# A change to a kernel

A Trainium2 kernel in raw Bass. Each change is traced through the code before it is run; then its result is given, and at the end why.

## The inputs

From the reference program:

~~~python
D_MODEL = 1024
BATCH = 1
SEQ = 256
DEPTH = 2
EPS = 1e-6
ROPE_THETA = 10000.0
N_BRANCH = 3
LRU_WIDTH = 512
LRU_BLOCKS = 8
LRU_BLOCK = LRU_WIDTH // LRU_BLOCKS
LRU_CONV = 4
LRU_C = 8.0
RET_HEADS = 8
RET_DK = 64
RET_DV = 64
RET_CHUNK = 128
MLA_HEADS = 8
MLA_Q_RANK = 384
MLA_KV_RANK = 256
MLA_NOPE = 64
MLA_ROPE = 32
MLA_V = 64
ATTN_BLOCK = 128
D_FF = 2816
FFN_CONV = 3
IN_SIZES = (LRU_WIDTH, LRU_WIDTH,
            RET_HEADS * RET_DK, RET_HEADS * RET_DK, RET_HEADS * RET_DV, RET_HEADS * RET_DV,
            MLA_Q_RANK, MLA_KV_RANK, MLA_ROPE,
            N_BRANCH * D_MODEL)
N_IN = (2 * LRU_WIDTH + 2 * RET_HEADS * RET_DK + 2 * RET_HEADS * RET_DV
        + MLA_Q_RANK + MLA_KV_RANK + MLA_ROPE + N_BRANCH * D_MODEL)
kernel_name = "hybrid_lru_retention_mla_convglu"
~~~

The reference program's inputs, by name, type and shape:

~~~text
x: float32 [1, 256, 1024]
c: float32 [1, 1024]
positions: int32 [1, 256]
ada_w: float32 [2, 1024, 6144]
ada_b: float32 [2, 6144]
mix_pre_g: float32 [2, 1024]
mix_post_g: float32 [2, 1024]
w_in: float32 [2, 1024, 6816]
lru_conv_w: float32 [2, 4, 512]
lru_conv_b: float32 [2, 512]
lru_wa: float32 [2, 8, 64, 64]
lru_ba: float32 [2, 512]
lru_wx: float32 [2, 8, 64, 64]
lru_bx: float32 [2, 512]
lru_lambda: float32 [2, 512]
lru_wo: float32 [2, 512, 1024]
ret_wo: float32 [2, 512, 1024]
mla_q_norm_g: float32 [2, 384]
mla_w_uq: float32 [2, 384, 768]
mla_kv_norm_g: float32 [2, 256]
mla_w_ukv: float32 [2, 256, 1024]
mla_wo: float32 [2, 512, 1024]
w_out: float32 [2, 1024, 1024]
ffn_pre_g: float32 [2, 1024]
ffn_post_g: float32 [2, 1024]
ffn_w_up: float32 [2, 1024, 5632]
ffn_conv_w: float32 [2, 3, 5632]
ffn_conv_b: float32 [2, 5632]
ffn_w_down: float32 [2, 2816, 1024]
~~~

## The kernel

This version passes the check below. Parts that the changes do not touch are left out, as marked.

~~~python
from contextlib import ExitStack
import numpy as np
import concourse.bass as bass
from concourse import mybir
P = 128
F32 = mybir.dt.float32
F32R = mybir.dt.float32r
I32 = mybir.dt.int32
ACT = mybir.ActivationFunctionType
ALU = mybir.AluOpType
AX_X = mybir.AxisListType.X
EPS = 1e-6
ROPE_THETA = 10000.0
LRU_C = 8.0
RING = 3
# ... lines 16 to 21 left out
    def at(self, l, k):
        return l * self.n + k
def constants(seq):
    f = np.arange(P)
    ident = np.eye(P)
# ... lines 27 to 31 left out
        half = dim // 2
# ... lines 33 to 44 left out
    diag = np.where(np.arange(P)[None, :] <= np.arange(P)[:, None], 0.0, -1e30)
# ... lines 46 to 48 left out
    eps = np.full((P, 1), EPS)
# ... lines 50 to 62 left out
def vectors(inputs):
    L = inputs["ada_b"].shape[0]
# ... lines 65 to 70 left out
def trunk_kernel(nc, A, consts, out):
    L, N_ADA, D = A["ada_rows"].shape
    T = A["x"].shape[1]
    DK = D // P
    TC = T // P
    FF = A["ffn_w_down"].shape[1]
    NFF = FF // P
# ... lines 78 to 81 left out
    QK, KVK = QR // P, KVR // P
    DQK = A["mla_w_uq"].shape[2] // HEADS
    NCONST = consts.shape[1]
# ... lines 85 to 95 left out
    J = {}
    def block(name, src, k, cols):
        J[name] = len(mixer_blocks)
# ... lines 99 to 124 left out
    NM = len(mixer_blocks)
    PAIRS = NFF // 2
    NB = NM + 3 * PAIRS
# ... lines 128 to 136 left out
        before = [b for b in range(j) if SLOT[b] == SLOT[j]]
        return before[-1] if before else max(b for b in range(NB) if SLOT[b] == SLOT[j]) - NB
    ctx = ExitStack()
    with ctx:
        def sb(name, shape, dt=F32):
            return ctx.enter_context(nc.sbuf_tensor(name, shape, dt))
        def sem(name):
            return ctx.enter_context(nc.semaphore(name))
        def sig(name, per_layer):
            return Sig(sem(name), per_layer)
        PS = ctx.enter_context(nc.psum_tensor("banks", [P, 8, 512], F32))
        raw = sb("raw", [P, RING, 2048])
# ... lines 149 to 151 left out
        h32 = sb("h32", [P, DK, T])
        h_hi = sb("h_hi", [P, DK, T], F32R)
        h_lo = sb("h_lo", [P, DK, T], F32R)
        adw = sb("adw", [P, 2, D])
        cbc = sb("cbc", [P, D])
        mraw = sb("mraw", [P, 3 * DK])
        grow = sb("grow", [P, D])
        cst = sb("cst", [P, NCONST])
# ... lines 160 to 162 left out
        mod = sb("mod", [P, 24])
        hscale = sb("hscale", [P, DK])
        gcol = sb("gcol", [P, DK])
        st = sb("st", [P, 16])
        sums, part = sb("sums", [P, 2, TC, 2]), sb("part", [P, 2, TC])
        diag = sb("diag", [P, TC, P])
# ... lines 169 to 173 left out
        AB = sb("AB", [P, 8, T])
        CD = sb("CD", [P, 8, T])
        EF = sb("EF", [P, 8, T])
# ... lines 177 to 187 left out
        pos_i = kr[:].bitcast(I32)
# ... lines 189 to 191 left out
        ident, ones = piece(0), piece(P)
        inv_ret, inv_mla, eps, q_eps, tiny = (piece(2 * P + i, 1) for i in range(5))
# ... lines 194 to 198 left out
        def PC(l, name, i=0, n=1):
            return par[:, l, col[name] + i:col[name] + i + n]
# ... lines 201 to 203 left out
        blk_used = sig("blk_used", NB)
        NT = 3 * DK
        ADA0 = 2 * DK
        c_in, cst_in, pos_in, x_in, vec_in = (sem(n) for n in ("c_in", "cst_in", "pos_in", "x_in", "vec_in"))
# ... lines 208 to 213 stand in the diff
        sp_a, sp_d = sem("sp_act"), sem("sp_dve")
        adw_in = [sem(f"adw_in{i}") for i in range(2)]
        ada_red = sig("ada_red", 2 * NT)
        tick, sp_tick = sem("pool_tick"), sem("sp_tick")
        mod_evac, mod_ready = sig("mod_evac", 2), sig("mod_ready", 2)
# ... lines 219 to 225 stand in the diff
        wbd_in = sig("wbd_in", 64)
        v_ps, v_ev = sig("v_ps", 1), sig("v_ev", 2)
        g_th, g_ev = sig("g_th", 2), sig("g_ev", 2)
# ... lines 229 to 256 left out
        out_done = sem("out_done")
        def ada0_buf(t):
            def half(b, i):
                return b[:, 4 * i:4 * i + 4, :].rearrange("p a b -> p (a b)")
# ... lines 261 to 266 stand in the diff
            eng.wait_ge(blk_used.s, blk_used.at(l, RING + j + 1))
        def gate_bank(m):
            return 4 if m == 0 else (6, 5)[m % 2]
        def block_shape(t, j):
            _, k, cols = mixer_blocks[j]
            return t[:, SLOT[j], 0:k * cols].rearrange("p (k n) -> p k n", k=k)
# ... lines 273 to 291 left out
        def rope_rows(h):
            r = (64 if h % 2 == 0 else 0) + 32 * (h % 4 // 2)
            return slice(r, r + 32)
        def ffn_shape(t, slot, kind):
            k = 2 if kind == "down" else DK
            return t[:, slot, :].rearrange("p (k n) -> p k n", k=k)
        blk = ctx.enter_context(nc.Block())
# ... lines 299 to 319 stand in the diff
                        continue
                    sp.wait_ge(lo_ready.s, lo_ready.at(l, RING + previous(j) + 1))
                    if l == 0 and j in (1, 2):
                        sp.wait_ge(ada0_red, (6, 9)[j - 1])
                    sp.sem_inc(sp_tick, 1)
                    sp.dma_start(block_shape(raw, j), src(l)).then_inc(slot_in(j).s, 16)
                    if j == 4:
                        sp.wait_ge(wbd_zero, 1)
                        for m, name in enumerate(("lru_wa", "lru_wx")):
                            for b in range(2):
                                blockw = A[name][bass.ds(l, 1)].rearrange("a (i b) h k -> (a b) h i k", b=2)[b]
                                sp.dma_start(wbd[64 * b:64 * b + 64, m, :, 64 * b:64 * b + 64], blockw).then_inc(wbd_in.s, 16)
                def up(l, c0, n):
                    return A["ffn_w_up"][bass.ds(l, 1)].rearrange("a (k p) n -> p (a k) n", p=P)[:, :, bass.ds(c0, n)]
                def load(j_wait, slot, kind, src):
                    sp.wait_ge(lo_ready.s, lo_ready.at(l, j_wait))
                    sp.sem_inc(sp_tick, 1)
                    sp.dma_start(ffn_shape(raw, slot, kind), src).then_inc(raw_in[slot].s, 16)
# ... lines 338 to 347 left out
            for n in range(2 * TC):
                c, cols = n // 2, slice(512 * (n % 2), 512 * (n % 2) + 512)
                sp.wait_ge(x_ready.s, x_ready.at(L, n + 1))
# ... lines 351 to 353 left out
        def _(pool):
# ... lines 355 to 371 left out
        def _(act):
# ... lines 373 to 381 left out
            def softplus_exp():
                act.wait_ge(sp_d, 2)
                A_(spt[:, 2], spt[:, 1], ACT.Exp, scale=-1.0).then_inc(sp_a, 1)
# ... lines 385 to 387 left out
            def split_hi(l, j, dst, src):
                act.wait_ge(slot_in(j).s, slot_in(j).at(l, 16 * (NTH[j] + 1)))
                act.wait_ge(blk_used.s, blk_used.at(l, RING + previous(j) + 1))
                A_(dst, src, ACT.Copy).then_inc(hi_ready.s, 1)
            def split_block(l, j):
                if j == J[("c", 2)]:
                    r = block_shape(raw, j)
                    d = w_hi[:, SLOT[j], :].rearrange("p (k n) -> p k n", k=DK)
                    act.wait_ge(slot_in(j).s, slot_in(j).at(l, 16 * (NTH[j] + 1)))
                    act.wait_ge(blk_used.s, blk_used.at(l, RING + previous(j) + 1))
                    A_(d[:, :, 0:P], r[:, :, 0:P], ACT.Copy)
                    A_(d[:, :, P:2 * P].rearrange("p k (q n) -> p k q n", q=4),
                       r[:, :, P:P + 32].unsqueeze(2).to_broadcast([P, DK, 4, 32]), ACT.Copy).then_inc(hi_ready.s, 1)
                elif j == J[("ukv", 0)]:
                    act.wait_ge(slot_in(j).s, slot_in(j).at(l, 16 * (NTH[j] + 1)))
                    act.wait_ge(blk_used.s, blk_used.at(l, RING + previous(j) + 1))
                    for d, r in zip(kv_parts(w_hi, j, True), kv_parts(raw, j, False)):
                        a = A_(d, r, ACT.Copy)
                    a.then_inc(hi_ready.s, 1)
                elif j in (J[("uq", 0)], J[("uq", 1)]):
                    act.wait_ge(slot_in(j).s, slot_in(j).at(l, 16 * (NTH[j] + 1)))
                    act.wait_ge(blk_used.s, blk_used.at(l, RING + previous(j) + 1))
                    for d, r in zip(uq_parts(w_hi, j, True), uq_parts(raw, j, False)):
                        a = A_(d, r, ACT.Copy)
                    a.then_inc(hi_ready.s, 1)
                elif j < NM:
# ... lines 414 to 443 stand in the diff
                    product_done(act, l, NM - 1 if ph == 0 else NB - 1)
                else:
                    act.wait_ge(y_ps.s, y_ps.at(l, 3 * ph + 2 * c + half + 1))
                junk = (CD, AB)[c][:].rearrange("p a b -> p (a b)")[:, 512 * half:512 * half + 512]
                A_(junk, PS[:, 2 * c + half, :], ACT.Square, accum_out=sums[:, 1, c, half:half + 1]).then_inc(p_ss.s, 1)
                act.wait_ge(p_ss.s, p_ss.at(l, 2 * n + half + 1))
                if half == 0:
                    A_(part[:, 1, c:c + 1], sums[:, 1, c, 0:1], ACT.Identity, scale=1.0 / D, bias=eps).then_inc(p_pt.s, 1)
                else:
                    act.wait_ge(p_pt.s, p_pt.at(l, n + 1))
                    A_(st[:, 8 + c:9 + c], sums[:, 1, c, 1:2], ACT.Sqrt, scale=1.0 / D,
                       bias=part[:, 1, c:c + 1]).then_inc(p_sq.s, 1)
            def half_end(l, ph, first):
                post_square(l, ph, 0, 0)
                post_square(l, ph, 0, 1)
                if l == L - 1 and ph == 1:
# ... lines 460 to 494 stand in the diff
                product_done(act, l, J[("v", 1)])
                A_(flat2(CD, 1), PS[:, 3, :], ACT.Copy).then_inc(v_ev.s, 1)
                for j in range(4, 9):
                    split_block(l, j)
                    if l == 0 and j in (4, 8):
                        sines((0, 2)[j // 8])
                for i in range(2):
                    product_done(act, l, J[("lx", i)])
                    for t in (2 * i, 2 * i + 1):
                        a = A_(EF[:, t, :], PS[:, (3, 1)[i], T * (t % 2):T * (t % 2) + T], ACT.Identity,
                               scale=PC(l, "lru_conv_w", 12 + t), bias=PC(l, "lru_conv_b", t))
# ... lines 506 to 509 left out
                def lru_gates(i):
                    for n in (2 * i, 2 * i + 1):
                        act.wait_ge(lr_ps.s, lr_ps.at(l, n + 1))
                        for b in range(2):
                            t = 2 * (n % 2) + b
                            a = A_(h32[:, (4 if i == 0 else 0) + t, :], PS[:, (5, 0, 3, 1)[n], T * b:T * b + T], ACT.Sigmoid,
                                   bias=PC(l, "lru_ba" if i == 0 else "lru_bx", t))
# ... lines 517 to 524 left out
                A_(flat2(tmp, 0), PS[:, 4, :], ACT.Square).then_inc(c_sq.s, 1)
# ... lines 526 to 617 left out
                def softmax_exp(p):
                    act.wait_ge(s_neg.s, s_neg.at(l, p + 1))
                    for b in range(2):
                        for c, cols in enumerate((slice(0, P), slice(P, 3 * P))):
                            a = A_(pbuf[:, b, cols], pbuf[:, b, cols], ACT.Exp, scale=lat_rc[:, c:c + 1],
                                   bias=sneg[:, c, b:b + 1], accum_out=ssum[:, c, 2 * p + b:2 * p + b + 1])
# ... lines 624 to 637 left out
                def merged_hi(i):
# ... lines 639 to 643 left out
                    A_(flat2(ob_hi if i < 2 else oa_hi, i % 2), flat2(h32, i), ACT.Copy, scale=0.5).then_inc(m_hi.s, 1)
# ... lines 645 to 665 left out
                merged_hi(3)
                split_block(l, NM - 1)
                act.wait_ge(st_zero, 1)
# ... lines 669 to 675 stand in the diff
                        act.wait_ge(f_t.s, f_t.at(l, i))
                    for b in range(2):
                        a = A_(EF[:, 2 * part + b, :], PS[:, 4 + part, T * b:T * b + T], ACT.Identity,
                               scale=par[:, l, bass.ds(i * 2 + col["tap2"] + NFF * (1 - part) + b, 1)],
                               bias=par[:, l, bass.ds(i * 2 + col["ffn_conv_b"] + NFF * (1 - part) + b, 1)])
                    a.then_inc(up_c0.s, 1)
                def gelu(i):
                    act.wait_ge(up_c.s, up_c.at(l, i * 2 + 1))
                    A_(flat2(EF, 0), flat2(EF, 0), ACT.Gelu_apprx_tanh).then_inc(f_gl.s, 1)
                def hidden_hi(i, half=0):
                    act.wait_ge(f_t.s, f_t.at(l, i + 1))
                    A_(flat2(oa_hi, half), flat2(tmp, 0), ACT.Copy).then_inc(f_hi.s, 1)
                def ffn_split(i, part):
                    slot = SLOT[NM + 2 + part]
                    j = i * 3 + (NM + 2 + part)
                    act.wait_ge(raw_in[slot].s, raw_in[slot].at(l, i * 16 + 16 * (NTH[NM + 2 + part] + 1)))
                    act.wait_ge(blk_used.s, blk_used.at(l, j + 1))
                    A_(w_hi[:, slot, :], raw[:, slot, :], ACT.Copy).then_inc(hi_ready.s, 1)
# ... lines 694 to 721 left out
        def _(dve):
# ... lines 723 to 745 left out
            def softplus(stage):
# ... lines 747 to 752 left out
                elif stage == 1:
                    dve.wait_ge(sp_a, 1)
                    V.tensor_scalar(spt[:, 3], spt[:, 2], 1.0, None, ALU.add).then_inc(sp_d, 1)
# ... lines 756 to 760 left out
                    step(V.scalar_tensor_tensor(spt[:, 6], spt[:, 5], 0.0, spt[:, 6], ALU.max, ALU.add))
                else:
                    dve.wait_ge(sp_a, 2)
                    step(V.tensor_tensor(spt[:, 6], spt[:, 6], spt[:, 4], ALU.add))
                    for l0 in range(L):
                        for name, sign in (("-8sp", -LRU_C), ("8sp", LRU_C)):
                            ins = V.tensor_scalar(par[:, l0, col[name]:col[name] + WK], spt[:, 6, WK * l0:WK * l0 + WK], sign,
                                                  None, ALU.mult)
# ... lines 769 to 777 stand in the diff
                dve.wait_ge(adw_in[n % 2], (l * NT + n // 2 + 1) * 16)
                V.scalar_tensor_tensor(adw[:, n % 2, :], adw[:, n % 2, :], 1.0, cbc[:], ALU.mult, ALU.mult,
                                       accum_out=mraw[:, n % NT:n % NT + 1]).then_inc(ada_red.s, 1)
            V.memset(st[:, 12:16], 0.0).then_inc(st_zero, 1)
            def split_lo(l, j, dst, whole, hi):
                dve.wait_ge(hi_ready.s, hi_ready.at(l, j + 1))
                V.tensor_tensor(dst, whole, hi, ALU.subtract).then_inc(lo_ready.s, 1)
            def split_block(l, j):
                if j == J[("c", 2)]:
                    r = block_shape(raw, j)
                    h = w_hi[:, SLOT[j], :].bitcast(F32).rearrange("p (k n) -> p k n", k=DK)
                    d = w_lo[:, SLOT[j], :].rearrange("p (k n) -> p k n", k=DK)
                    dve.wait_ge(hi_ready.s, hi_ready.at(l, j + 1))
                    V.tensor_tensor(d[:, :, 0:P], r[:, :, 0:P], h[:, :, 0:P], ALU.subtract)
                    V.tensor_tensor(d[:, :, P:2 * P].rearrange("p k (q n) -> p k q n", q=4),
                                    r[:, :, P:P + 32].unsqueeze(2).to_broadcast([P, DK, 4, 32]),
                                    h[:, :, P:2 * P].rearrange("p k (q n) -> p k q n", q=4),
                                    ALU.subtract).then_inc(lo_ready.s, 1)
                elif j == J[("ukv", 0)]:
                    dve.wait_ge(hi_ready.s, hi_ready.at(l, j + 1))
                    for d, r, h in zip(kv_parts(w_lo, j, True), kv_parts(raw, j, False), kv_parts(w_hi, j, "read")):
                        v = V.tensor_tensor(d, r, h, ALU.subtract)
                    v.then_inc(lo_ready.s, 1)
                elif j in (J[("uq", 0)], J[("uq", 1)]):
                    dve.wait_ge(hi_ready.s, hi_ready.at(l, j + 1))
                    for d, r, h in zip(uq_parts(w_lo, j, True), uq_parts(raw, j, False), uq_parts(w_hi, j, "read")):
                        v = V.tensor_tensor(d, r, h, ALU.subtract)
                    v.then_inc(lo_ready.s, 1)
                elif j < NM:
                    _, k, cols = mixer_blocks[j]
                    n = k * cols
                    s = SLOT[j]
                    split_lo(l, j, w_lo[:, s, 0:n], raw[:, s, 0:n], w_hi[:, s, 0:n].bitcast(F32))
                else:
                    s = SLOT[j]
                    split_lo(l, j, w_lo[:, s, :], raw[:, s, :], w_hi[:, s, :].bitcast(F32))
            def inverse_rms(l, n, c):
                dve.wait_ge(n_sq.s, n_sq.at(l, n + 1))
                V.reciprocal(st[:, 4 + c:5 + c], st[:, 2 + c:3 + c]).then_inc(n_rs.s, 1)
                dve.wait_ge(n_rs.s, n_rs.at(l, n + 1))
                V.tensor_scalar(diag[:, c, :], ident, st[:, 4 + c:5 + c], None, ALU.mult).then_inc(n_dg.s, 1)
            def shift_scale(l, ph):
                dve.wait_ge(ada_red.s, l * (2 * NT) + NT * ph)
                V.tensor_tensor(mod[:, 0:2 * DK], mraw[:, DK:3 * DK], PC(l, "ada_b", 24 * ph, 2 * DK),
                                ALU.add).then_inc(mod_evac.s, 1)
# ... lines 823 to 842 stand in the diff
                                ALU.add).then_inc(gate_evac.s, 1)
                dve.wait_ge(gate_evac.s, gate_evac.at(l, ph + 1))
                V.tensor_tensor(gcol[:], mod[:, 2 * DK:], PC(l, ("mix_post_g", "ffn_post_g")[ph], 0, DK),
                                ALU.mult).then_inc(gcol_ready.s, 1)
            def gated(l, ph, c, half):
                cols = slice(512 * half, 512 * half + 512)
# ... lines 849 to 851 left out
                V.tensor_tensor(y, PS[:, 2 * c + half, :], grow[:, cols], ALU.mult).then_inc(p_y.s, 1)
            def residual(l, ph, c):
                n = 2 * ph + c
                dve.wait_ge(p_sq.s, p_sq.at(l, n + 1))
                V.reciprocal(st[:, 10 + c:11 + c], st[:, 8 + c:9 + c]).then_inc(p_rs.s, 1)
                dve.wait_ge(p_rs.s, p_rs.at(l, n + 1))
                for half in range(2):
                    cols = slice(512 * half, 512 * half + 512)
                    dve.wait_ge(p_y.s, p_y.at(l, 2 * n + half + 1))
                    y = (CD, AB)[c][:].rearrange("p a b -> p (a b)")[:, cols]
                    V.scalar_tensor_tensor(x[:, c, cols], y, st[:, 10 + c:11 + c], x[:, c, cols], ALU.mult,
                                           ALU.add).then_inc(x_ready.s, 1)
            def half_end(l, ph, first):
                last = l == L - 1 and ph == 1
                l2, n2 = (l, 2) if ph == 0 else (l + 1, 0)
                if not last:
                    shift_scale(l2, 1 - ph)
# ... lines 869 to 871 left out
                if last:
                    gated(l, ph, 1, 0)
# ... lines 874 to 894 stand in the diff
                return t[:].unsqueeze(1).to_broadcast([P, 2, T])
# ... lines 896 to 916 stand in the diff
                    product_done(dve, l, J[("q", 0)] + i)
                    if i >= 2:
                        dve.wait_ge(rot_ps.s, rot_ps.at(l, i - 1))
                    two = tmp[:, 2 * (i % 2):2 * (i % 2) + 2, :]
                    V.tensor_tensor(AB[:, 2 * i:2 * i + 2, :], rope_bank(i), twice(cosr), ALU.mult).then_inc(rot_c.s, 1)
                    V.tensor_tensor(two, rope_bank(i), twice(sinr), ALU.mult).then_inc(rot_t.s, 1)
                def rope_sum(i):
                    dve.wait_ge(rot_ps.s, rot_ps.at(l, i + 1))
                    dve.wait_ge(rot_c.s, rot_c.at(l, i + 1))
                    V.tensor_tensor(AB[:, 2 * i:2 * i + 2, :], AB[:, 2 * i:2 * i + 2, :], rope_bank(i), ALU.add).then_inc(rope.s, 1)
                mixer_split(l, 3)
                if l == 0:
                    dve.wait_ge(pos_in, 16)
# ... lines 930 to 1103 left out
                def attended_low(c):
                    dve.wait_ge(m_ohi.s, m_ohi.at(l, c + 1))
                    cs = slice(P * c, P * c + P)
# ... lines 1107 to 1157 left out
                        merged_lo(m - 9)
                merged_lo(2)
                merged_lo(3)
# ... lines 1161 to 1167 stand in the diff
                        d = 2 - tap
                        for b in range(2):
                            v = V.scalar_tensor_tensor(
                                EF[:, 2 * part + b, d:T], PS[:, 4 + part, T * b:T * b + T - d],
                                par[:, l, bass.ds(i * 2 + col[f"tap{tap}"] + NFF * (1 - part) + b, 1)],
                                EF[:, 2 * part + b, d:T], ALU.mult, ALU.add)
# ... lines 1174 to 1178 left out
                def hidden(i):
                    dve.wait_ge(f_gl.s, f_gl.at(l, i + 1))
                    dve.wait_ge(up_c.s, up_c.at(l, i * 2 + 2))
                    V.tensor_tensor(flat2(tmp, 0), flat2(EF, 1), flat2(EF, 0), ALU.mult).then_inc(f_t.s, 1)
                def hidden_lo(i, half=0):
                    dve.wait_ge(f_hi.s, f_hi.at(l, i + 1))
                    V.tensor_tensor(flat2(oa_lo, half), flat2(tmp, 0), flat2(oa_hi, half).bitcast(F32), ALU.subtract).then_inc(f_lo.s, 1)
                def ffn_split(i, part):
                    slot = SLOT[NM + 2 + part]
                    dve.wait_ge(hi_ready.s, hi_ready.at(l, i * 3 + (NM + 3 + part)))
                    V.tensor_tensor(w_lo[:, slot, :], raw[:, slot, :], w_hi[:, slot, :].bitcast(F32), ALU.subtract).then_inc(lo_ready.s, 1)
# ... lines 1190 to 1199 left out
                def ffn_sum(i, b):
                    dve.wait_ge(adw_in[b], i * 16 + ((l * NT + NT // 2 + 2) * 16))
                    V.scalar_tensor_tensor(adw[:, b, :], adw[:, b, :], 1.0, cbc[:], ALU.mult, ALU.mult,
                                           accum_out=mraw[:, bass.ds(i * 2 + (2 + b), 1)]).then_inc(ada_red.s, 1)
# ... lines 1204 to 1224 left out
                    ada_sum(l, 2 * NT - 2)
                conv(i * 2 + 1, 1, i)
                hidden(i)
# ... lines 1228 to 1234 stand in the diff
            MM = nc.tensor.matmul
            def mm3(ps, w_pair, a_pair, first, last, weights_move=False):
                (wh, wl), (ah, al) = w_pair, a_pair
                for n, (w, a) in enumerate(((wh, al), (wl, ah), (wh, ah))):
                    lhs, rhs = (a, w) if weights_move else (w, a)
                    ins = MM(ps, lhs, rhs, start=first and n == 0, stop=last and n == 2)
                return ins
            pe.wait_ge(cst_in, 16)
            def flat2(t, i):
                return t[:, 2 * i:2 * i + 2, :].rearrange("p a b -> p (a b)")
# ... lines 1245 to 1254 stand in the diff
                for k in range(4):
# ... lines 1256 to 1261 stand in the diff
                pe.wait_ge(lo_ready.s, lo_ready.at(l, RING + j + 1))
            def h_pair(k, cs=slice(0, T)):
                return h_hi[:, k, cs], h_lo[:, k, cs]
            def two_tiles(l, j, bank):
                ready(l, j)
                if j == J[("c", 2)]:
                    wh, wl = (t[:, SLOT[j], :].rearrange("p (k n) -> p k n", k=DK) for t in (w_hi, w_lo))
                else:
                    wh, wl = weights(j)
                for b in range(2):
                    for k in range(DK):
                        ins = mm3(PS[:, bank, T * b:T * b + T],
                                  (wh[:, k, P * b:P * b + P], wl[:, k, P * b:P * b + P]), h_pair(k), k == 0, k == DK - 1)
                ins.then_inc(blk_used.s, 1)
# ... lines 1276 to 1299 stand in the diff
                    if i == 0:
                        pe.wait_ge(tables_in, 16)
                        pe.wait_ge(v_ev.s, v_ev.at(l, 2))
                    pe.wait_ge(rot_c.s, rot_c.at(l, i + 1))
                    pe.wait_ge(rot_t.s, rot_t.at(l, i + 1))
                    MM(PS[:, (2, 4, 5, 0)[i], :], rot_r, flat2(tmp, i % 2), start=True, stop=True).then_inc(rot_ps.s, 1)
# ... lines 1306 to 1327 left out
                def ret_score(h):
                    r = slice(64 * (h % 2), 64 * (h % 2) + 64)
                    q, k = AB[r, h // 2, :], AB[r, 4 + h // 2, :]
                    bank = (5, 0)[h % 2]
# ... lines 1332 to 1383 left out
                def uq(i):
                    j = J[("uq", i)]
                    ready(l, j)
                    wh, wl = weights(j)
# ... lines 1388 to 1481 left out
                def merge_y(b, i, wj):
# ... lines 1483 to 1485 left out
                    wh, wl = weights(wj)
                    oh, ol = ((oa_hi, oa_lo), (ob_hi, ob_lo), (oa_hi, oa_lo))[b]
                    for t in range(2):
                        cols = slice(P * (2 * (i % 2) + t), P * (2 * (i % 2) + t) + P)
# ... lines 1490 to 1493 left out
                def merge_gate(m):
# ... lines 1495 to 1498 left out
                    wh, wl = weights(gj)
# ... lines 1500 to 1548 left out
                def out_proj(i, c):
                    hi, lo = (ob_hi, ob_lo) if i < 2 else (oa_hi, oa_lo)
                    wh, wl = weights(J[("out", i)])
                    cs = slice(P * c, P * c + P)
                    for half in range(2):
                        ns = slice(512 * half, 512 * half + 512)
                        for k in range(2):
                            kk = 2 * (i % 2) + k
                            ins = mm3(PS[:, 2 * c + half, :], (wh[:, k, ns], wl[:, k, ns]), (hi[:, kk, cs], lo[:, kk, cs]),
                                      i == 0 and k == 0, i == 3 and k == 1, weights_move=True)
                        if i == 3 and (c, half) != (1, 1):
                            ins.then_inc(y_ps.s, 1)
                    if c == 1:
                        ins.then_inc(blk_used.s, 1)
                for i, c in ((0, 0), (0, 1), (1, 0), (1, 1), (2, 0), (3, 0), (2, 1), (3, 1)):
                    if c == 0:
                        pe.wait_ge(m_lo.s, m_lo.at(l, i + 1))
# ... lines 1566 to 1571 stand in the diff
                    wh, wl = ffn_shape(w_hi, slot, "up"), ffn_shape(w_lo, slot, "up")
                    for b in range(2):
                        for k in range(DK):
                            ins = mm3(PS[:, 4 + part, T * b:T * b + T],
                                      (wh[:, k, P * b:P * b + P], wl[:, k, P * b:P * b + P]), h_pair(k), k == 0, k == DK - 1)
                    ins.then_inc(blk_used.s, 1)
                def down_proj(i, slot, j_done, first, last, c, pair_half=0):
# ... lines 1579 to 1581 left out
                    wh, wl = ffn_shape(w_hi, slot, "down"), ffn_shape(w_lo, slot, "down")
                    cs = slice(P * c, P * c + P)
                    for half in range(2):
                        ns = slice(512 * half, 512 * half + 512)
                        for k in range(2):
                            kk = 2 * pair_half + k
                            ins = mm3(PS[:, 2 * c + half, :], (wh[:, k, ns], wl[:, k, ns]), (oa_hi[:, kk, cs], oa_lo[:, kk, cs]),
                                      first and k == 0, last and k == 1, weights_move=True)
                        if last and (c, half) != (1, 1):
                            ins.then_inc(y_ps.s, 1)
# ... lines 1592 to 1597 stand in the diff
                up_proj(1, 1, SLOT[NM + 1], RING + NM + 2)
                def up_pair(i):
                    pe.wait_ge(up_c.s, up_c.at(l, i * 2 - 1))
                    up_proj(i * 2, 0, s_g, i * 3 + (RING + NM))
                    pe.wait_ge(up_c.s, up_c.at(l, i * 2))
                    up_proj(i * 2 + 1, 1, s_u, i * 3 + (RING + NM + 1))
                def pair(i, first):
# ... lines 1605 to 1615 left out
                for c in range(TC):
                    down_proj(i - 1, s_d, i * 3 + (RING + NM + 2), False, False, c)
                for c in range(TC):
# ... lines 1619 to 1624 stand in the diff
def kernel(**inputs):
    import concourse.bacc as bacc
    from concourse.bass_utils import run_bass_kernel_spmd as run
# ... lines 1628 to 1644 left out
~~~

## The check

Each version is built for the chip and then run in the instruction-level simulator with its race detector on. The run must end, and the outputs must be finite and agree with the reference within bounds. A version can fail by a data race, a semaphore race, a deadlock, NaN or inf, wrong values, a read of memory that it has not written, or a refusal by the build. The simulator fills memory that was never written with NaN and refuses most reads of bytes that still belong to an earlier tile.

## Change 1, to the kernel above

~~~diff
--- before.py
+++ after.py
@@ -208,6 +208,7 @@
         tables_in = sem("tables_in")
         ada_in = [sem(f"ada_in{i}") for i in range(ADA0 // 2)]
         ada0_red, wbd_zero = sem("ada0_red"), sem("wbd_zero")
+        mod0_evac, mod0_ready = sem("mod0_evac"), sem("mod0_ready")
         sig_c, c_ready, pro = sem("sig_c"), sem("c_ready"), sem("pro_dve")
         st_zero = sem("st_zero")
         ang_ready, trig_ready = sem("ang_ready"), sem("trig_ready")
@@ -219,7 +220,7 @@
         gate_evac, gcol_ready = sig("gate_evac", 2), sig("gcol_ready", 2)
         x_ready = sig("x_ready", 8)
         n_ss, n_pt, n_sq, n_rs, n_dg = sig("n_ss", 8), sig("n_pt", 4), sig("n_sq", 4), sig("n_rs", 4), sig("n_dg", 4)
-        n_tp, n_ha, n_hd, n_hi, n_lo = sig("n_tp", 8), sig("n_ha", 4), sig("n_hd", 4), sig("n_hi", 8), sig("n_lo", 8)
+        n_tp, n_ha, n_hd, n_hi, n_lo = (sig(n, 8) for n in ("n_tp", "n_ha", "n_hd", "n_hi", "n_lo"))
         grow_ps, grow_ev = sig("grow_ps", 4), sig("grow_ev", 4)
         y_ps = sig("y_ps", 6)
         p_ss, p_pt, p_sq, p_rs, p_y = sig("p_ss", 8), sig("p_pt", 4), sig("p_sq", 4), sig("p_rs", 4), sig("p_y", 8)
@@ -261,6 +262,10 @@
             return (half(EF, 0), adw[:, 0, :], half(EF, 1), raw[:, 1, 0:D], adw[:, 1, :], raw[:, 1, D:2 * D], raw[:, 2, 0:D], grow[:],
                     raw[:, 2, D:2 * D], half(h32, 0), half(h32, 1), half(AB, 0), half(CD, 0), half(EF, 0), half(AB, 1),
                     half(CD, 1))[t]
+        FIRST = [8 * part + 4 * half + k for half in range(2) for k in range(4) for part in range(2)]
+        ACT_BANK, DVE_BANK = ((4, 5), (0, 1)), ((6, 7), (3, 2))
+        def h_step(l, n, c, half):
+            return 2 * half + c + 1 if l == 0 and n < 2 else 2 * n + half + 1
         def slot_in(j):
             return raw_in[SLOT[j]]
         def product_done(eng, l, j):
@@ -299,21 +304,21 @@
         @blk.sync
         def _(sp):
             sp.dma_start(cbc[:], A["c"][0, :].partition_broadcast(P)).then_inc(c_in, 16)
-            sp.dma_start(pos_i, A["positions"][0, :].partition_broadcast(P)).then_inc(pos_in, 16)
             sp.dma_start(cst[:, 0:NFIRST], consts[:, 0:NFIRST]).then_inc(cst_in, 16)
-            for t in range(ADA0):
-                if t == 13:
+            for n, t in enumerate(FIRST):
+                if n == 13:
                     sp.wait_ge(ada0_red, 1)
-                if t == 14:
+                if n == 14:
                     sp.wait_ge(c_ready, 1)
-                sp.dma_start(ada0_buf(t), A["ada_rows"][0, P * t:P * t + P, :]).then_inc(ada_in[t // 2], 16)
-                if t == 1:
+                sp.dma_start(ada0_buf(n), A["ada_rows"][0, P * t:P * t + P, :]).then_inc(ada_in[n // 2], 16)
+                if n == 1:
                     sp.dma_start(x[:], A["x"].rearrange("o (c p) d -> p (o c) d", p=P)).then_inc(x_in, 16)
-                if t == 3:
+                if n == 3:
                     sp.dma_start(par[:], A["vectors"]).then_inc(vec_in, 16)
-                if t == 13:
+                if n == 7:
                     j, (src, k, cols) = 0, mixer_blocks[0]
                     sp.dma_start(block_shape(raw, j), src(0)).then_inc(slot_in(j).s, 16)
+            sp.dma_start(pos_i, A["positions"][0, :].partition_broadcast(P)).then_inc(pos_in, 16)
             for l in range(L):
                 for j, (src, k, cols) in enumerate(mixer_blocks):
                     if l == 0 and j == 0:
@@ -414,30 +419,30 @@
                     split_hi(l, j, block_shape(w_hi, j), block_shape(raw, j))
                 else:
                     split_hi(l, j, w_hi[:, SLOT[j], :], raw[:, SLOT[j], :])
-            def mean_square(l, n, c):
+            def square(l, n, c, half):
                 junk = (lat, tmp)[c][:].rearrange("p a b -> p (a b)")
-                for half in range(2):
-                    cols = slice(512 * half, 512 * half + 512)
-                    act.wait_ge(x_ready.s, x_ready.at(l, 2 * n + half + 1))
-                    A_(junk[:, cols], x[:, c, cols], ACT.Square, accum_out=sums[:, 0, c, half:half + 1]).then_inc(n_ss.s, 1)
-                    act.wait_ge(n_ss.s, n_ss.at(l, 2 * n + half + 1))
-                    if half == 0:
-                        A_(part[:, 0, c:c + 1], sums[:, 0, c, 0:1], ACT.Identity, scale=1.0 / D, bias=eps).then_inc(n_pt.s, 1)
-                act.wait_ge(n_pt.s, n_pt.at(l, n + 1))
-                A_(st[:, 2 + c:3 + c], sums[:, 0, c, 1:2], ACT.Sqrt, scale=1.0 / D, bias=part[:, 0, c:c + 1]).then_inc(n_sq.s, 1)
-            def modulate(l, n, c):
+                cols = slice(512 * half, 512 * half + 512)
+                act.wait_ge(x_ready.s, x_ready.at(l, 2 * n + half + 1))
+                A_(junk[:, cols], x[:, c, cols], ACT.Square, accum_out=sums[:, 0, c, half:half + 1]).then_inc(n_ss.s, 1)
+                act.wait_ge(n_ss.s, n_ss.at(l, 2 * n + half + 1))
+                if half == 0:
+                    A_(part[:, 0, c:c + 1], sums[:, 0, c, 0:1], ACT.Identity, scale=1.0 / D, bias=eps).then_inc(n_pt.s, 1)
+                else:
+                    act.wait_ge(n_pt.s, n_pt.at(l, n + 1))
+                    A_(st[:, 2 + c:3 + c], sums[:, 0, c, 1:2], ACT.Sqrt, scale=1.0 / D, bias=part[:, 0, c:c + 1]).then_inc(n_sq.s, 1)
+            def modulate(l, n, c, half):
                 cs = slice(P * c, P * c + P)
-                act.wait_ge(n_tp.s, n_tp.at(l, 2 * n + 1))
-                for k in range(4):
-                    a = A_(h32[:, k, cs], PS[:, (4, 0)[c], P * k:P * k + P], ACT.Identity,
+                act.wait_ge(n_tp.s, n_tp.at(l, 2 * n + half + 1))
+                for i in range(2):
+                    k = 4 * half + i
+                    a = A_(h32[:, k, cs], PS[:, ACT_BANK[c][half], P * i:P * i + P], ACT.Identity,
                            scale=hscale[:, k:k + 1], bias=mod[:, k:k + 1])
                 a.then_inc(n_ha.s, 1)
-            def h_high(l, n, c):
-                cs = slice(P * c, P * c + P)
-                for half, ready in enumerate((n_ha, n_hd)):
-                    act.wait_ge(ready.s, ready.at(l, n + 1))
-                    ks = slice(4 * half, 4 * half + 4)
-                    A_(h_hi[:, ks, cs], h32[:, ks, cs], ACT.Copy).then_inc(n_hi.s, 1)
+            def h_high(l, n, c, half):
+                cs, ks = slice(P * c, P * c + P), slice(4 * half, 4 * half + 4)
+                act.wait_ge(n_ha.s, n_ha.at(l, h_step(l, n, c, half)))
+                act.wait_ge(n_hd.s, n_hd.at(l, h_step(l, n, c, half)))
+                A_(h_hi[:, ks, cs], h32[:, ks, cs], ACT.Copy).then_inc(n_hi.s, 1)
             def post_square(l, ph, c, half):
                 n = 2 * ph + c
                 if (c, half) == (1, 1):
@@ -460,35 +465,56 @@
                     post_square(l, ph, 1, 0)
                     post_square(l, ph, 1, 1)
                     return
-                l2, n2 = (l, 2) if ph == 0 else (l + 1, 0)
-                mean_square(l2, n2, 0)
+                l2, n = (l, 2) if ph == 0 else (l + 1, 0)
+                square(l2, n, 0, 0)
+                square(l2, n, 0, 1)
                 post_square(l, ph, 1, 0)
                 post_square(l, ph, 1, 1)
                 act.wait_ge(mod_ready.s, mod_ready.at(l, ph + 2))
-                modulate(l2, n2, 0)
-                h_high(l2, n2, 0)
-            def half_start(l, ph, first):
-                n = 2 * ph + 1
-                if l + ph > 0:
-                    mean_square(l, n, 1)
-                modulate(l, n, 1)
-                h_high(l, n, 1)
-                split_block(l, first + 1)
-                split_block(l, first + 2)
+                if ph == 0:
+                    modulate(l2, n, 0, 0)
+                    modulate(l2, n, 0, 1)
+                    square(l2, n + 1, 1, 0)
+                    square(l2, n + 1, 1, 1)
+                    h_high(l2, n, 0, 0)
+                    h_high(l2, n, 0, 1)
+                else:
+                    split_block(l2, 1)
+                    modulate(l2, n, 0, 0)
+                    h_high(l2, n, 0, 0)
+                    modulate(l2, n, 0, 1)
+                    square(l2, n + 1, 1, 0)
+                    h_high(l2, n, 0, 1)
+                    square(l2, n + 1, 1, 1)
+                for half in range(2):
+                    modulate(l2, n + 1, 1, half)
+                    h_high(l2, n + 1, 1, half)
+                if ph == 0:
+                    split_block(l2, first + 1)
+                split_block(l2, first + 2)
             def gate_rows(l, ph, i, bank):
                 act.wait_ge(grow_ps.s, grow_ps.at(l, 2 * ph + i + 1))
                 A_(grow[:, 512 * i:512 * i + 512], PS[:, bank, :], ACT.Copy).then_inc(grow_ev.s, 1)
             def flat2(t, i):
                 return t[:, 2 * i:2 * i + 2, :].rearrange("p a b -> p (a b)")
-            mean_square(0, 0, 0)
-            mean_square(0, 1, 1)
+            for c in range(TC):
+                square(0, c, c, 0)
+                square(0, c, c, 1)
+            act.wait_ge(mod0_ready, 1)
+            modulate(0, 0, 0, 0)
+            modulate(0, 1, 1, 0)
+            h_high(0, 0, 0, 0)
+            split_block(0, 0)
+            h_high(0, 1, 1, 0)
             act.wait_ge(mod_ready.s, 1)
-            modulate(0, 0, 0)
-            split_block(0, 0)
-            h_high(0, 0, 0)
+            modulate(0, 0, 0, 1)
+            modulate(0, 1, 1, 1)
+            h_high(0, 0, 0, 1)
+            h_high(0, 1, 1, 1)
+            split_block(0, 1)
+            split_block(0, 2)
             act.dma_start(cst[:, NFIRST:NCONST], consts[:, NFIRST:NCONST]).then_inc(tables_in, 16)
             for l in range(L):
-                half_start(l, 0, 0)
                 act.wait_ge(v_ps.s, v_ps.at(l, 1))
                 A_(flat2(CD, 0), PS[:, 6, :], ACT.Copy).then_inc(v_ev.s, 1)
                 split_block(l, 3)
@@ -669,7 +695,6 @@
                 A_(st[:, 14:15], st[:, 12:13], ACT.Sqrt)
                 split_block(l, NM)
                 half_end(l, 0, NM)
-                half_start(l, 1, NM)
                 def conv(n, part, i, first=False):
                     product_done(act, l, NM + part if first else i * 3 + (NM - 1 + part))
                     if not first:
@@ -769,9 +794,10 @@
                     ins.then_inc(sp_d, 1)
             dve.wait_ge(c_ready, 1)
             def ada0_tiles(first, last):
-                for t in range(first, last):
-                    dve.wait_ge(ada_in[t // 2], 32)
-                    V.scalar_tensor_tensor(ada0_buf(t), ada0_buf(t), 1.0, cbc[:], ALU.mult, ALU.mult,
+                for n in range(first, last):
+                    t = FIRST[n]
+                    dve.wait_ge(ada_in[n // 2], 32)
+                    V.scalar_tensor_tensor(ada0_buf(n), ada0_buf(n), 1.0, cbc[:], ALU.mult, ALU.mult,
                                            accum_out=mraw[:, DK + t:DK + t + 1]).then_inc(ada0_red, 1)
             ada0_tiles(0, 6)
             def ada_sum(l, n):
@@ -823,20 +849,18 @@
                 dve.wait_ge(mod_evac.s, mod_evac.at(l, ph + 1))
                 V.scalar_tensor_tensor(hscale[:], mod[:, 8:16], 1.0, PC(l, ("mix_pre_g", "ffn_pre_g")[ph], 0, DK), ALU.add,
                                        ALU.mult).then_inc(mod_ready.s, 1)
-            def modulate(l, n, c):
-                bank = (5, 1)[c]
+            def modulate(l, n, c, half):
                 cs = slice(P * c, P * c + P)
-                dve.wait_ge(n_tp.s, n_tp.at(l, 2 * n + 2))
-                for k in range(4, DK):
-                    v = V.tensor_scalar(h32[:, k, cs], PS[:, bank, P * (k - 4):P * (k - 3)],
+                dve.wait_ge(n_tp.s, n_tp.at(l, 2 * n + half + 1))
+                for i in range(2):
+                    k = 4 * half + 2 + i
+                    v = V.tensor_scalar(h32[:, k, cs], PS[:, DVE_BANK[c][half], P * i:P * i + P],
                                         hscale[:, k:k + 1], mod[:, k:k + 1], ALU.mult, ALU.add)
                 v.then_inc(n_hd.s, 1)
-            def h_low(l, n, c):
-                cs = slice(P * c, P * c + P)
-                for half in range(2):
-                    ks = slice(4 * half, 4 * half + 4)
-                    dve.wait_ge(n_hi.s, n_hi.at(l, 2 * n + half + 1))
-                    V.tensor_tensor(h_lo[:, ks, cs], h32[:, ks, cs], h_hi[:, ks, cs].bitcast(F32), ALU.subtract).then_inc(n_lo.s, 1)
+            def h_low(l, n, c, half):
+                cs, ks = slice(P * c, P * c + P), slice(4 * half, 4 * half + 4)
+                dve.wait_ge(n_hi.s, n_hi.at(l, h_step(l, n, c, half)))
+                V.tensor_tensor(h_lo[:, ks, cs], h32[:, ks, cs], h_hi[:, ks, cs].bitcast(F32), ALU.subtract).then_inc(n_lo.s, 1)
             def gate_column(l, ph):
                 dve.wait_ge(ada_red.s, l * (2 * NT) + (NT * ph + DK))
                 V.tensor_tensor(mod[:, 2 * DK:], mraw[:, 0:DK], PC(l, "ada_b", 24 * ph + 2 * DK, DK),
@@ -874,21 +898,29 @@
                     gated(l, ph, 1, 1)
                     residual(l, ph, 1)
                     return
+                if ph == 1:
+                    split_block(l2, 0)
                 gated(l, ph, 1, 0)
                 inverse_rms(l2, n2, 0)
                 gated(l, ph, 1, 1)
                 residual(l, ph, 1)
                 dve.wait_ge(mod_ready.s, mod_ready.at(l, ph + 2))
-                modulate(l2, n2, 0)
-                h_low(l2, n2, 0)
-            def half_start(l, ph, first):
-                n = 2 * ph + 1
-                if l + ph > 0:
-                    inverse_rms(l, n, 1)
-                modulate(l, n, 1)
-                h_low(l, n, 1)
-                split_block(l, first + 1)
-                split_block(l, first + 2)
+                modulate(l2, n2, 0, 0)
+                modulate(l2, n2, 0, 1)
+                if ph == 0:
+                    inverse_rms(l2, n2 + 1, 1)
+                h_low(l2, n2, 0, 0)
+                h_low(l2, n2, 0, 1)
+                if ph == 1:
+                    split_block(l2, 1)
+                    inverse_rms(l2, n2 + 1, 1)
+                modulate(l2, n2 + 1, 1, 0)
+                modulate(l2, n2 + 1, 1, 1)
+                h_low(l2, n2 + 1, 1, 0)
+                h_low(l2, n2 + 1, 1, 1)
+                if ph == 0:
+                    split_block(l2, first + 1)
+                split_block(l2, first + 2)
             def flat2(t, i):
                 return t[:, 2 * i:2 * i + 2, :].rearrange("p a b -> p (a b)")
             def twice(t):
@@ -896,21 +928,43 @@
             dve.wait_ge(cst_in, 16)
             inverse_rms(0, 0, 0)
             inverse_rms(0, 1, 1)
-            ada0_tiles(6, ADA0)
+            ada0_tiles(6, 8)
+            dve.wait_ge(ada0_red, 8)
+            dve.wait_ge(vec_in, 16)
+            def halves(t, half):
+                return t.rearrange("p (a b) -> p a b", a=2)[:, :, 4 * half:4 * half + 4]
+            V.tensor_tensor(halves(mod[:, 0:2 * DK], 0), halves(mraw[:, DK:3 * DK], 0), halves(PC(0, "ada_b", 0, 2 * DK), 0),
+                            ALU.add).then_inc(mod0_evac, 1)
+            dve.wait_ge(mod0_evac, 1)
+            V.scalar_tensor_tensor(hscale[:, 0:4], mod[:, 8:12], 1.0, PC(0, "mix_pre_g", 0, 4), ALU.add,
+                                   ALU.mult).then_inc(mod0_ready, 1)
+            dve.wait_ge(mod0_ready, 1)
+            modulate(0, 0, 0, 0)
+            modulate(0, 1, 1, 0)
+            ada0_tiles(8, 10)
+            h_low(0, 0, 0, 0)
+            split_block(0, 0)
+            h_low(0, 1, 1, 0)
+            ada0_tiles(10, ADA0)
             dve.wait_ge(ada0_red, ADA0)
-            dve.wait_ge(vec_in, 16)
-            shift_scale(0, 0)
+            V.tensor_tensor(halves(mod[:, 0:2 * DK], 1), halves(mraw[:, DK:3 * DK], 1), halves(PC(0, "ada_b", 0, 2 * DK), 1),
+                            ALU.add).then_inc(mod_evac.s, 1)
+            dve.wait_ge(mod_evac.s, 1)
+            V.scalar_tensor_tensor(hscale[:, 4:8], mod[:, 12:16], 1.0, PC(0, "mix_pre_g", 4, 4), ALU.add,
+                                   ALU.mult).then_inc(mod_ready.s, 1)
             dve.wait_ge(mod_ready.s, 1)
-            modulate(0, 0, 0)
-            split_block(0, 0)
-            h_low(0, 0, 0)
+            modulate(0, 0, 0, 1)
+            modulate(0, 1, 1, 1)
+            h_low(0, 0, 0, 1)
+            h_low(0, 1, 1, 1)
+            split_block(0, 1)
+            split_block(0, 2)
             mixer_sums = {j: n for n, j in enumerate((3, 5, 7, 8, 9, 10, 11, 12, 14, 16))}
             def mixer_split(l, j):
                 split_block(l, j)
                 if j in mixer_sums:
                     ada_sum(l, mixer_sums[j])
             for l in range(L):
-                half_start(l, 0, 0)
                 def rope_bank(i):
                     return PS[:, (2, 4, 5, 0)[i], :].rearrange("p (a b) -> p a b", a=2)
                 def rope_parts(i):
@@ -1161,7 +1215,6 @@
                 split_block(l, NM - 1)
                 split_block(l, NM)
                 half_end(l, 0, NM)
-                half_start(l, 1, NM)
                 def conv(n, part, i, first=False):
                     dve.wait_ge(up_c0.s, up_c0.at(l, n + 1))
                     for tap in (1, 0):
@@ -1228,7 +1281,6 @@
                 hidden_lo(i, 1)
                 if l + 1 < L:
                     ada_sum(l, 2 * NT - 1)
-                    split_block(l + 1, 0)
                 half_end(l, 1, 0)
         @blk.tensor
         def _(pe):
@@ -1245,10 +1297,10 @@
             def to_features(l, n, c):
                 pe.wait_ge(n_dg.s, n_dg.at(l, n + 1))
                 for half in range(2):
-                    bank = (4, 0)[c] + half
                     for k in range(4):
                         kk = 4 * half + k
-                        ins = MM(PS[:, bank, P * k:P * k + P], x[:, c, P * kk:P * kk + P], diag[:, c, :], start=True, stop=True)
+                        bank, i = (ACT_BANK if k < 2 else DVE_BANK)[c][half], k % 2
+                        ins = MM(PS[:, bank, P * i:P * i + P], x[:, c, P * kk:P * kk + P], diag[:, c, :], start=True, stop=True)
                     ins.then_inc(n_tp.s, 1)
             def gate_rows(l, ph, i, bank):
                 pe.wait_ge(gcol_ready.s, gcol_ready.at(l, ph + 1))
@@ -1256,6 +1308,9 @@
                     g = gcol[:, 4 * i + k:4 * i + k + 1].to_broadcast([P, P])
                     ins = MM(PS[:, bank, P * k:P * k + P], g, ident, start=True, stop=True)
                 ins.then_inc(grow_ps.s, 1)
+            def keep_going(bank, count):
+                for _ in range(count):
+                    MM(PS[:, bank, 0:2 * P], ident, cst[:, 0:2 * P], start=True, stop=True)
             def weights(j):
                 return block_shape(w_hi, j), block_shape(w_lo, j)
             def ready(l, j):
@@ -1276,24 +1331,28 @@
             to_features(0, 0, 0)
             to_features(0, 1, 1)
             for l in range(L):
-                pe.wait_ge(mod_ready.s, mod_ready.at(l, 1))
-                for c in range(TC):
-                    for i in range(2):
-                        j = J[("v", i)]
-                        if c == 0:
-                            if i == 1 and l > 0:
-                                to_features(l, 1, 1)
-                            ready(l, j)
-                        pe.wait_ge(n_lo.s, n_lo.at(l, 2 * c + i + 1))
-                        wh, wl = weights(j)
-                        for k in range(4):
-                            kk = 4 * i + k
-                            ins = mm3(PS[:, (6, 3)[c], :], (wh[:, k, :], wl[:, k, :]), h_pair(kk, slice(P * c, P * c + P)),
-                                      kk == 0, kk == DK - 1, weights_move=True)
-                        if c == 1:
-                            ins.then_inc(blk_used.s, 1)
-                        elif i == 1:
-                            ins.then_inc(v_ps.s, 1)
+                def v_product(c, i):
+                    j = J[("v", i)]
+                    ready(l, j)
+                    pe.wait_ge(n_lo.s, n_lo.at(l, h_step(l, c, c, i)))
+                    wh, wl = weights(j)
+                    for k in range(4):
+                        kk = 4 * i + k
+                        ins = mm3(PS[:, (6, 3)[c], :], (wh[:, k, :], wl[:, k, :]), h_pair(kk, slice(P * c, P * c + P)),
+                                  kk == 0, kk == DK - 1, weights_move=True)
+                    if c == 1:
+                        ins.then_inc(blk_used.s, 1)
+                    elif i == 1:
+                        ins.then_inc(v_ps.s, 1)
+                v_product(0, 0)
+                if l == 0:
+                    v_product(1, 0)
+                    v_product(0, 1)
+                else:
+                    to_features(l, 1, 1)
+                    v_product(0, 1)
+                    v_product(1, 0)
+                v_product(1, 1)
                 for i in range(4):
                     two_tiles(l, J[("q", 0)] + i, (2, 4, 5, 0)[i])
                 def rotate(i):
@@ -1566,6 +1625,7 @@
                         ready(l, J[("out", i)])
                     out_proj(i, c)
                 to_features(l, 2, 0)
+                keep_going(0, 6)
                 pe.wait_ge(mod_ready.s, mod_ready.at(l, 2))
                 def up_proj(n, part, slot, j_done):
                     pe.wait_ge(lo_ready.s, lo_ready.at(l, j_done))
@@ -1592,6 +1652,8 @@
                     if c == 1:
                         ins.then_inc(blk_used.s, 1)
                 to_features(l, 3, 1)
+                pe.wait_ge(n_lo.s, n_lo.at(l, 6))
+                keep_going(4, 3)
                 pe.wait_ge(n_lo.s, n_lo.at(l, 8))
                 s_g, s_u, s_d = SLOT[NM + 2], SLOT[NM + 3], SLOT[NM + 4]
                 up_proj(0, 0, SLOT[NM], RING + NM + 1)
@@ -1619,6 +1681,7 @@
                     down_proj(i, SLOT[NB - 1], RING + NB, False, True, c, 1)
                 if l + 1 < L:
                     to_features(l + 1, 0, 0)
+                    keep_going(0, 4)
     return nc
 _INS = ["x", "c", "positions", "w_in", "lru_wa", "lru_wx", "lru_wo", "ret_wo", "mla_w_uq", "mla_w_ukv", "mla_wo", "w_out",
         "ffn_w_up", "ffn_w_down"]
~~~

### Trace

1. The hunks, in order.
 - Semaphores: adds `mod0_evac` and `mod0_ready`. `n_ha` and `n_hd` go from 4 to 8 per layer.
 - Helpers: `FIRST`, `ACT_BANK = ((4, 5), (0, 1))`, `DVE_BANK = ((6, 7), (3, 2))`, `h_step`.
 - Sync queue: the adaLN tiles of layer 0 are loaded in `FIRST` order into `ada0_buf(n)`. Block 0 is loaded at n == 7, and positions last.
 - ACT: `square`, `modulate` and `h_high` work per half; `half_end` absorbs `half_start`; there is a new prologue.
 - DVE: `ada0_tiles` uses `FIRST`; `modulate` and `h_low` work per half; the prologue interleaves tiles 6 to 15 with modulation; the split of the next layer's block 0 moves into `half_end`.
 - PE: `to_features` spreads over four banks per c; `keep_going` is added; `v_product` gets a new order.

2. Tile order. `FIRST` for half 0 gives t = 0, 8, 1, 9, 2, 10, 3, 11; for half 1 it gives 4, 12, 5, 13, 6, 14, 7, 15. Tile n writes `mraw[:, DK + t]`. `halves(mraw[:, DK:3 * DK], 0)` takes offsets 0..3 and 8..11, exactly the first eight. `dve.wait_ge(ada0_red, 8)` covers them. Half 1 takes 4..7 and 12..15 after `ada0_red` reaches 16. `hscale[:, 0:4]` uses `mod[:, 8:12]` and `hscale[:, 4:8]` uses `mod[:, 12:16]`. The columns agree.

3. Load semaphores. `ada_in[n // 2]` receives two DMAs of 16, and the wait is for 32, the full count of both. The sync waits for raw slots 1 and 2 are `ada0_red` at 6 and 9. Slot 1 holds buffers 3 and 5, slot 2 holds 6 and 8, and the reduction still runs in n order. These close. Block 0 at n == 7 goes to its own raw slot; the buffer list names only `raw[:, 1]` and `raw[:, 2]`, while `SLOT` itself is left out.

4. Layer 0 counts. ACT modulates (c0,h0), (c1,h0), (c0,h1), (c1,h1), so `n_ha` is 1, 2, 3, 4. `h_step(0, n, c, half)` = 2·half + c + 1 gives 1, 2, 3, 4 for the same calls. DVE uses the same order for `n_hd`, `h_high` for `n_hi` and `h_low` for `n_lo`. `n_tp` is counted c0h0, c0h1, c1h0, c1h1, and `2 * n + half + 1` matches. The counts hold.

5. Which memory does early modulation write, and who owns it then? ACT executes `A_(h32[:, k, cs], PS[...])` for k = 0, 1, and DVE executes `V.tensor_scalar(h32[:, k, cs], ...)` for k = 2, 3. Both happen in the new prologue once `mod0_ready` is 1.
 The buffer list, counted from 0: half(EF,0), adw0, half(EF,1), raw1 low, adw1, raw1 high, raw2 low, grow, raw2 high, `half(h32, 0)`, `half(h32, 1)`, half(AB,0), half(CD,0), half(EF,0), half(AB,1), half(CD,1). So `ada0_buf(9)` is `h32[:, 0:4, :]` and `ada0_buf(10)` is `h32[:, 4:8, :]`. With T = 256, four rows are 1024 elements, the whole width of a tile.

6. Is buffer 9 finished before half 0 is modulated? The DVE order is `ada0_tiles(0, 6)`, `ada0_tiles(6, 8)`, the half 0 mod and hscale, `modulate(0, 0, 0, 0)`, `modulate(0, 1, 1, 0)`, and only then `ada0_tiles(8, 10)`. Tile 9 is consumed after both modulations. In the version before, `ada0_tiles(6, ADA0)` and `wait_ge(ada0_red, ADA0)` preceded every `modulate`, so h32 was free.

7. Does anything order the DMA into buffer 9 before the write? The sync queue issues n = 9 with `.then_inc(ada_in[4], 16)`. The first wait on `ada_in[4]` is inside `ada0_tiles(8, 10)`, on DVE, after the modulation. `mod0_ready` carries only `ada_in[0]` to `ada_in[3]`, the constants, the vectors and x. Could n = 7's completion imply that of n = 9? No: n = 9 is issued later, and the Trainium skill on DMA says even an earlier issue on one queue is no completion order; only the full semaphore count is. The DMA write of `h32[:, 0:4, :]` and the ACT and DVE writes of `h32[:, 0..3, cs]` are therefore unordered: a write-write race.

8. A second conflict in the same place: `ada0_tiles(8, 10)` for n = 9 runs `V.scalar_tensor_tensor(ada0_buf(9), ada0_buf(9), 1.0, cbc[:], ...)`, writing all of `h32[:, 0:4, :]` in place. ACT's `h_high(0, 0, 0, 0)` reads `h32[:, 0:4, 0:128]` after `n_ha` ≥ 1 and `n_hd` ≥ 1. Both are reached before tile 9 is processed, and no wait separates that read from tile 9's write. `h_low(0, 0, 0, 0)`, later on DVE, subtracts from the overwritten h32. Even if the DMA landed early, the modulated values would overwrite the ada row that tile 9 sums, and `mraw[:, DK + 12]` (`FIRST[9]` = 12) would be wrong.

9. Buffer 10, `h32[:, 4:8, :]`, is consumed in `ada0_tiles(10, ADA0)` before `mod_ready`, and rows 4..7 are modulated after that. This one closes.

10. Banks in layer 0. `to_features` fills 4, 6, 5, 7 for c = 0 and 0, 3, 1, 2 for c = 1. `v_product(0, 0)` writes bank 6 after `n_lo` ≥ 1, and DVE's read of bank 6 precedes that `h_low`. `v_product(1, 0)` writes bank 3 after `n_lo` ≥ 2, after DVE's read of bank 3. `two_tiles` reuses 2, 4, 5, 0 after `n_lo` ≥ 4. For l > 0, `v_product(1, 0)` waits for 3, which is h_step with n = 1. These close.

11. `keep_going(0, 6)` writes bank 0 after `to_features(l, 2, 0)`, whose `n_dg` wait follows post-square, residual and square for c = 0, so ACT has finished with bank 0. DVE's reads of it feed that residual through `p_y`. `keep_going(4, 3)` follows `n_lo` ≥ 6, which needs `h_low(l, 2, 0, 1)` and so both `n_ha` steps of c = 0; ACT has read bank 4. `keep_going(0, 4)` at the layer end follows the same chain as the first. The operands are `ident` and `cst[:, 0:2 * P]`, ident and ones.

12. Waits for ever: with ph = 0, ACT modulates c = 0 and then squares c = 1, while DVE modulates and then runs `inverse_rms`, which needs only `n_sq`; its `h_low` comes later. With ph = 1, ACT's `h_high(l2, 0, 0, 1)` precedes its second c = 1 square, and DVE's `h_low` calls precede `inverse_rms`. No cycle shows.

13. Forecast: the prologue reuses `h32[:, 0:4, :]` while it still serves as landing buffer 9. The missing order with the DMA, and between tile 9's in-place write and ACT's `h_high`, exists on every schedule and is met early in layer 0. Wrong values would follow, but the race detector should report first.

Verdict before the run: it fails with a data race (chance of passing: 3 in 100).

### Result

The version failed with a data race.

~~~text
RaceCondition: Single-core race (core 0)
WRITE(h32) without proper synchronization with prior op WRITE(h32) that updates ada_in4 to 32, but this WRITE only waited on ada_in4 >= 0. The prior op is SDMA packets on HWDGE queue of SP (qSPDynamicHW) engines 0,1,2,3,4,5,6,7,8,9,10,11,12,13,14,15 (#14 on engine 0).
Prior Instruction I-66 :  SP DMACopy out=[dt.float32@h32_set:[[2048, 128], [1, 1024]]] in=[dt.float32@in_ada_rows_set+1572864:[[1024, 128], [1, 1024]]] queue=qSPDynamicHW mode=Copy oob_is_err=True cce_op=AluOpType.bypass single_packet=False ant_dge_precooked=True  update:S[ada_in4]+=16
Current Instruction I-501 : ACT Activation wait:S[n_tp]>=1 out=[dt.float32@h32_set:[[2048, 128], [1, 128]]] in=[dt.float32@banks_set+2048:[[4096, 128], [1, 128]], dt.float32@mod_set:[[24, 128], [1, 1]], dt.float32@hscale_set:[[8, 128], [1, 1]], 0] func=ActivationFunctionType.Identity 
~~~

## Trying a fix

Steps 5 to 7 found this: I-66 is the tile load for n = 9, which raises ada_in4 to 32, and I-501 is ACT's first modulate write to h32, after n_tp >= 1. Step 8's in-place overwrite shares the cause. Tile 9 needs another landing buffer.

~~~diff
--- before.py
+++ after.py
@@ -261,6 +261,6 @@
                 return b[:, 4 * i:4 * i + 4, :].rearrange("p a b -> p (a b)")
             return (half(EF, 0), adw[:, 0, :], half(EF, 1), raw[:, 1, 0:D], adw[:, 1, :], raw[:, 1, D:2 * D], raw[:, 2, 0:D], grow[:],
-                    raw[:, 2, D:2 * D], half(h32, 0), half(h32, 1), half(AB, 0), half(CD, 0), half(EF, 0), half(AB, 1),
-                    half(CD, 1))[t]
+                    raw[:, 2, D:2 * D], half(EF, 0), half(h32, 1), half(AB, 0), half(CD, 0), half(AB, 1), half(CD, 1),
+                    half(EF, 0))[t]
         FIRST = [8 * part + 4 * half + k for half in range(2) for k in range(4) for part in range(2)]
         ACT_BANK, DVE_BANK = ((4, 5), (0, 1)), ((6, 7), (3, 2))
@@ -307,8 +307,10 @@
             sp.dma_start(cst[:, 0:NFIRST], consts[:, 0:NFIRST]).then_inc(cst_in, 16)
             for n, t in enumerate(FIRST):
+                if n == 9:
+                    sp.wait_ge(ada0_red, 1)
                 if n == 13:
-                    sp.wait_ge(ada0_red, 1)
-                if n == 14:
                     sp.wait_ge(c_ready, 1)
+                if n == 15:
+                    sp.wait_ge(ada0_red, 10)
                 sp.dma_start(ada0_buf(n), A["ada_rows"][0, P * t:P * t + P, :]).then_inc(ada_in[n // 2], 16)
                 if n == 1:
~~~

Tile 9 lands in EF's first half after tile 0 is reduced; tile 15 reuses it after ten reductions. Those ten need only loads already issued, so the new wait should not deadlock. AB and CD keep their c_ready wait, and no tile touches h32 rows 0 to 3. Tile 15 is consumed before mod_ready. The main risk is a second fault, hidden so far, in left-out lines or in the rewritten half steps. Chance of passing: 77 in 100.

The patched version passed the check.

The pass confirms that no load or reduction of tile 9 now conflicts with modulation, and that the added wait for ten reductions does not deadlock in the simulator; the patched version was not run on a chip. It cures the fault: tile 9 never lands in h32. Given up is some load overlap: n = 9 to 12 now wait for the first reduction, and n = 15, with the positions and block loads behind it on the sync queue, waits until DVE has modulated half 0. The try's sentence on `c_ready` holds only for the second halves of AB and CD, at n = 13 and 14; the first halves, at n = 11 and 12, are issued ahead of that wait, as they were before the patch. Buffer 10 keeps h32 rows 4 to 7, which are modulated only after `mod_ready`.

## Why change 1 failed

The deciding rule comes from the Trainium skill on DMA: only the full semaphore count says that the data has landed, so a buffer may be written again behind that count and behind its reader; here the write was behind neither. Before the change, `ada0_tiles(6, ADA0)` and `dve.wait_ge(ada0_red, ADA0)` preceded every layer 0 `modulate`. A chip would be exposed too: a late DMA overwrites modulated values, and an early one loses the row before tile 9 sums it.

The trace in hindsight. The forecast of the trace was right, by the true cause; steps 5 to 7 decided it.

Step 8 has one false sentence: "Both are reached before tile 9 is processed". Only DVE's `n_hd` is ordered before tile 9; `n_ha` comes from ACT, and DVE does not wait for it before `ada0_tiles(8, 10)`. The fault of step 8 stands all the same, since tile 9's in-place write is unordered with ACT's accesses. The patched version lacks it, as tile 9 lies in EF.

The word "only" in step 7's list of what `mod0_ready` carries is too narrow: DVE also waits for `c_ready` before its first tile. The conclusion stands, since the message shows that ACT's write had waited for none of `ada_in4`.

The later pass also fits the closures of steps 10 to 12 in the simulator. Step 3 left the slot of block 0 to `SLOT`, whose lines are left out.

To carry over. When work is moved ahead of the end of a load loop that borrows working buffers as landing space, list which borrowed buffers are still unconsumed at the new point, and check that the first write of each waits for its DMA's full count and for its reader.
